# A change to a kernel

A Trainium2 kernel in Tile. Each change is traced through the code before it is run; then its result is given, and at the end why.

## The inputs

From the reference program:

~~~python
D_MODEL = 1024
BATCH = 1
SEQ = 512
DEPTH = 1
HEAD_DIM = 64
N_FOX_HEADS = 8
N_SB_HEADS = 8
FOX_WIDTH = N_FOX_HEADS * HEAD_DIM
SB_WIDTH = N_SB_HEADS * HEAD_DIM
IN_COLS = 3 * FOX_WIDTH + N_FOX_HEADS + 3 * SB_WIDTH + 2 * D_MODEL
D_FF = 2816
CONV_WIDTH = 3
Q_BLOCK = 128
LN_EPS = 1e-5
N_MOD = 6
DEEPNORM_ALPHA = (2.0 * DEPTH) ** 0.25
DEEPNORM_BETA = (8.0 * DEPTH) ** -0.25
ATTN_SCALE = HEAD_DIM ** -0.5
kernel_name = "fox_stickbreak_gated_hybrid_deepnorm_adaln"
_drawn_inputs = setup_inputs
def setup_inputs(seed: int = 0) -> dict:
    key = jax.random.key(seed)
    ks = jax.random.split(key, 17)
    f32 = jnp.float32
    d = D_MODEL
    nrm = lambda k, shape, s: jax.random.normal(k, shape, f32) * s
    return {
        "x": nrm(ks[0], (BATCH, SEQ, d), 1.0),
        "c": nrm(ks[1], (BATCH, d), 1.0),
        "w_ada": nrm(ks[2], (d, N_MOD * d), 0.1 * d ** -0.5),
        "b_ada": nrm(ks[3], (N_MOD * d,), 0.01),
        "w_in": nrm(ks[4], (d, IN_COLS), d ** -0.5),
        "b_forget": jnp.linspace(1.0, 5.0, N_FOX_HEADS, dtype=f32) + nrm(ks[5], (N_FOX_HEADS,), 0.1),
        "w_fox_proj": nrm(ks[6], (FOX_WIDTH, d), FOX_WIDTH ** -0.5),
        "w_sb_proj": nrm(ks[7], (SB_WIDTH, d), SB_WIDTH ** -0.5),
        "w_o": nrm(ks[8], (d, d), DEEPNORM_BETA * d ** -0.5),
        "ln1_g": 1.0 + nrm(ks[9], (d,), 0.02),
        "ln1_b": nrm(ks[10], (d,), 0.02),
        "w_up": nrm(ks[11], (d, 2 * D_FF), d ** -0.5),
        "conv_w": nrm(ks[12], (CONV_WIDTH, 2 * D_FF), CONV_WIDTH ** -0.5),
        "conv_b": nrm(ks[13], (2 * D_FF,), 0.01),
        "w_down": nrm(ks[14], (D_FF, d), DEEPNORM_BETA * D_FF ** -0.5),
        "ln2_g": 1.0 + nrm(ks[15], (d,), 0.02),
        "ln2_b": nrm(ks[16], (d,), 0.02),
    }
def setup_inputs(seed=0):
    import zlib
    import numpy as np
    out = dict(_drawn_inputs(seed))
    spreads = {}
    factors = {'b_ada': 6.635,
     'ln1_g': 2.728,
     'ln1_b': 2.798,
     'conv_b': 8.0,
     'ln2_g': 2.859,
     'ln2_b': 2.858}
    for name, (base, spread) in spreads.items():
        noise = np.random.default_rng([zlib.crc32(name.encode()), seed]).standard_normal(out[name].shape)
        drawn = base * np.exp(spread * noise) if base else spread * noise
        out[name] = __import__('jax').numpy.asarray(drawn.astype(out[name].dtype))
    for name, factor in factors.items():
        out[name] = (out[name] * factor).astype(out[name].dtype)
    return out
~~~

## The kernel

This version passes the check below. Parts that the changes do not touch are left out, as marked.

~~~python
from contextlib import ExitStack
import concourse.bass as bass
import concourse.tile as tile
from concourse import mybir
from concourse.masks import make_identity
from concourse._compat import with_exitstack
F32 = mybir.dt.float32
F32R = mybir.dt.float32r
BF16 = mybir.dt.bfloat16
AF = mybir.ActivationFunctionType
ALU = mybir.AluOpType
AX = mybir.AxisListType
PSUM = bass.MemoryType.PSUM
P = 128
T = 512
D = 1024
KT = D // P
NB = T // P
DFF = 2816
FT = DFF // P
FP = FT // 2
H = T // 2
NH = 8
ALPHA = 2.0 ** 0.25
EPS = 1e-5
NEG = -1.0e30
W1C = 904
NG = 5
# ... lines 29 to 58 stand in the diff
    st0 = ExitStack()
    early = st0.enter_context(tc.tile_pool(name="early", bufs=1))
    cnt = [0]
    def nm(s):
        cnt[0] += 1
        return f"{s}_{cnt[0]}"
    def bank():
        return pp.tile([P, 512], F32, name=nm("ps"), tag="ps")
    def paced(start, after):
        d = mybir.DependencyInfo(mybir.DependencyClass.Sync, mybir.DependencyReason.DATA)
        tc.add_manual_dep(start.ins, after.ins.name, d, reason="paced")
    def const(shape, dt, s):
        return cons.tile(shape, dt, name=s, tag=s)
    def fl(ap):
        return ap.bitcast(F32)
    def hi_of(o, i, scale=1.0):
        S.activation(o, i, AF.Copy, scale=scale)
    def lo_of(o, i, hi):
        return V.tensor_tensor(o, i, fl(hi), ALU.subtract)
# ... lines 78 to 80 left out
    S.dma_start(cbc[:, 0:512], crow[:, 0:512].broadcast_to([P, 512]))
    cTs = const([P, KT], F32, "cTs")
    bcols = const([P, 4, KT], F32, "bcols")
    bcd = S.dma_start(bcols, bcol)
# ... lines 85 to 88 left out
    G.memset(ones, 1.0)
    sgt = const([P, 1], F32, "sgt")
    with tc.issue_after(bcd.ins):
        S.activation(sgt, ones[:, 0:1], AF.Sigmoid)
# ... lines 93 to 98 left out
    G.memset(zerob, 0.0)
    mska = const([P, P], BF16, "mska")
    G.affine_select(mska, zerob, pattern=[[-1, P]], compare_op=ALU.is_ge, fill=NEG, base=0, channel_multiplier=1)
    dg = const([P, 512], F32, "dg")
    G.memset(dg[:, 0:384], 0.0)
    G.tensor_copy(dg[:, 384:512], ident)
# ... lines 105 to 107 left out
    def z(dt, s, shape=(P, 512)):
        return zp.tile(list(shape), dt, name=nm(s), tag="z", bufs=NZ)
    def mm3(ps, wh, wl, ah, al, first, last):
        PE.matmul(ps, wh, ah, start=first, stop=False)
        PE.matmul(ps, wh, al, start=False, stop=False)
        return PE.matmul(ps, wl, ah, start=False, stop=last)
    items = []
    state = {"load": 0, "proc": 0}
    def add_item(src, proc, cols=1024):
        items.append([src, proc, cols, None, None])
        return len(items) - 1
    def weights(i, ahead=AHEAD):
        while state["load"] < min(len(items), i + LOADS):
            it = items[state["load"]]
            it[3] = stg.tile([P, 1024], F32, name=nm("raw"), tag="raw", bufs=LOADS)
            c = 0
            for src in it[0] if isinstance(it[0], list) else [it[0]]:
                w = src.shape[-1]
                nc.sync.dma_start(it[3][:, c : c + w], src)
                c += w
            state["load"] += 1
            while state["proc"] <= state["load"] - LOADS:
                process()
        while state["proc"] < min(len(items), i + 1 + ahead):
            process()
        return items[i][4]
    def process():
        it = items[state["proc"]]
        if state["proc"] < EARLY:
            with tc.issue_after(state["k" if state["proc"] else "after"].ins):
# ... lines 138 to 140 left out
        state["proc"] += 1
    def split_proc(r, cols=1024):
        h = stg.tile([P, 1024], F32R, name=nm("wh"), tag="wh", bufs=WBUFS)
        l = stg.tile([P, 1024], F32R, name=nm("wl"), tag="wl", bufs=WBUFS)
        state["hi"] = S.activation(h[:, 0:cols], r[:, 0:cols], AF.Copy)
        lo_of(l[:, 0:cols], r[:, 0:cols], h[:, 0:cols])
        return h, l
    uh, ul, w1s, mods = [], [], [], []
    grp = [bank() for _ in range(8)]
    pend = {}
    fpad = early.tile([P, KT, P], F32R, name="fpad", tag="fpad")
    G.memset(fl(fpad), 0.0)
    PE.matmul(grp[0], ones[0:1, :], cbr, start=True, stop=True)
    S.activation(cbc[:, 512:1024], grp[0], AF.Copy)
    for n in range(WARM):
        PE.matmul(grp[5], warm[:, 0:P], warm, start=True, stop=True)
    def mod_sum(w, col, wt, c, e):
        o = modr[:, w, col, e : e + 1]
        return V.scalar_tensor_tensor(wt[:, c], wt[:, c], 1.0, cbc[:, c], ALU.mult, ALU.mult, accum_out=o)
    def mod_col(w, col, wt):
        mod_sum(w, col, wt, slice(0, D), 0)
        b, o = bcols[:, w, col : col + 1], modc[:, w, col : col + 1]
        return V.tensor_tensor(o, modr[:, w, col, 0:1], b, ALU.add)
    def first_load(j):
        wa = [early.tile([P, D], F32, name=nm("wa"), tag="wa", bufs=5) for _ in range(2)]
        r = stg.tile([P, 1024], F32, name=nm("raw"), tag="raw", bufs=LOADS)
        xt = z(F32, "xt")
        if j == 0:
            for e in range(2):
                c = slice(e * 512, (e + 1) * 512)
# ... lines 171 to 184 left out
    def first_acc(j):
        wa = pend[j][0]
        if j == 0:
            for e in range(2):
                for q in range(2):
                    s = mod_sum(q, j, wa[q], slice(e * 512, (e + 1) * 512), e)
            with tc.issue_after(s.ins):
                for q in (1, 3):
                    V.tensor_scalar_add(bcols[:, q, :], bcols[:, q, :], 1.0)
            for q in range(2):
                raw = modr[:, q, j, :]
                state["modc"] = V.scalar_tensor_tensor(modc[:, q, j : j + 1], raw[:, 0:1], raw[:, 1:2], bcols[:, q, j : j + 1], ALU.add, ALU.add)
        else:
            mod_col(0, j, wa[0])
            state["modc"] = mod_col(1, j, wa[1])
    def first_split(j):
        r = pend[j][2]
        h = stg.tile([P, 1024], F32R, name=nm("wh"), tag="wh", bufs=WBUFS)
        l = stg.tile([P, 1024], F32R, name=nm("wl"), tag="wl", bufs=WBUFS)
        hi_of(h[:, 0:W1C if j else 384], r[:, 0:W1C if j else 384])
        pend[j][2:] = [h, l, r]
    def first_pad(j):
        h, l, r = pend[j][2:]
        if j == 0:
            hi_of(h[:, 384:W1C], r[:, 384:W1C])
            c = slice(384, W1C)
            lo_of(l[:, c], r[:, c], h[:, c])
        f = slice(W1C - NH, W1C)
        hi_of(fpad[:, j, 0:NH], r[:, f])
        lo_of(fpad[:, j, 64 : 64 + NH], r[:, f], h[:, f])
    def first_mod(j):
# ... lines 216 to 218 left out
        u = state["u"] = S.activation(a, xt, AF.Identity, bias=sh, scale=sc)
        if j:
            h, l, r = pend[j][2:]
            with tc.issue_after(state["modc"].ins):
                state["after"] = lo_of(l[:, 0:W1C], r[:, 0:W1C], h[:, 0:W1C])
            with tc.issue_after(u.ins):
                u = state["u"] = S.activation(xt, xt, AF.Identity, bias=sh, scale=sc)
            with tc.issue_after(state["after"].ins):
                state["after"] = lo_of(b, xt, a)
        else:
            h, l, r = pend[j][2:]
            ts = V.tensor_scalar(xt, xt, sc, sh, ALU.mult, ALU.add)
            with tc.issue_after(ts.ins):
                ts = lo_of(l[:, 0:384], r[:, 0:384], h[:, 0:384])
            with tc.issue_after(ts.ins):
                state["after"] = lo_of(b, xt, a)
        with tc.issue_after(u.ins), tc.issue_after(state["after"].ins):
            first_pad(j)
        uh.append(a)
        ul.append(b)
    def first_ops(j, g):
# ... lines 240 to 243 left out
        c = slice(g * P, (g + 1) * P)
        return [(h[:, c], a), (l[:, c], a), (h[:, c], b)]
    def first_mm(j, gs):
        ops = [(g, n, m) for g in gs for n, m in enumerate(first_ops(j, g))]
        if j < KT - 1:
            ops.sort(key=lambda o: o[1] + 3 * (o[0] == 7))
        for g, n, (w, u) in ops:
            PE.matmul(grp[g], w, u, start=j == 0 and n == 0, stop=j == KT - 1 and n == (1 if g == 7 else 2))
# ... lines 252 to 256 left out
    for j in range(KT):
        if j + 2 < KT:
            first_load(j + 2)
        if j + 1 < KT:
            with tc.issue_after(state["u"].ins):
                first_split(j + 1)
            with tc.issue_after(state["after"].ins):
# ... lines 264 to 278 left out
    for e in ptc:
        for t in e:
            G.memset(fl(t[:, 0:128]), 0.0)
    s2t = [att.tile([68, 512], F32R, name=f"s2_{i}", tag=f"s2_{i}") for i in range(4)]
    m2t = [att.tile([68, 512], F32R, name=f"m2_{i}", tag=f"m2_{i}") for i in range(4)]
    for t in s2t:
        G.memset(fl(t[64:68, :]), 1.0)
        G.memset(fl(t[64:66, :]), -1.0)
    for t in m2t:
        G.memset(fl(t[64:68, :]), 0.0)
    chi = att.tile([NH, 2, 512], F32R, name="chi", tag="chi")
    fq = [z(F32, "fq", (NH, 512)) for i in range(2)]
    def forget_evac():
        S.activation(fq[0], grp[7][64 : 64 + NH, :], AF.Copy)
        V.scalar_tensor_tensor(fq[1], grp[7][0:NH, :], bfs, fq[0], ALU.add, ALU.add)
    def forget(after):
        with tc.issue_after(after.ins):
# ... lines 296 to 306 left out
    gated = []
# ... lines 308 to 321 left out
    def q_evac(br, p, ps):
        for hh in range(2):
            h = 2 * p + hh
            r = slice(64 * hh, 64 * hh + 64)
            s1 = z(F32R, "s1")
            hi_of(s1[0:64, :], ps[r, :], 0.125)
            d = hd.setdefault((br, h), {})
            d["s1"] = s1
            if br == 0:
                s2 = s2t[slot_free(idx(br, h))]
                hi_of(s2[0:64, :], ps[r, :], 0.125)
# ... lines 333 to 335 left out
        for hh in range(2):
            r = slice(64 * hh, 64 * hh + 64)
            s1 = hd[(br, 2 * p + hh)]["s1"]
            V.scalar_tensor_tensor(s1[64:128, :], ps[r, :], 0.125, fl(s1[0:64, :]), ALU.mult, ALU.subtract)
    def k_evac(br, p, ps):
        for hh in range(2):
            h = 2 * p + hh
            r = slice(64 * hh, 64 * hh + 64)
            m1 = z(F32R, "m1")
            hi_of(m1[0:64, :], ps[r, :])
            hi_of(m1[64:128, :], ps[r, :])
            d = hd.setdefault((br, h), {})
            d["m1"], d["m2"] = m1, m2t[slot_free(idx(br, h))]
        for hh in range(2):
            r = slice(64 * hh, 64 * hh + 64)
            d = hd[(br, 2 * p + hh)]
            state["k"] = lo_of(d["m2"][0:64, :], ps[r, :], d["m1"][0:64, :])
    def v_evac(br, j, half, ps):
        vv = z(F32R, "vv")
        v3 = vv.rearrange("s (p q d) -> s p q d", q=4, d=64)
        p3 = ps[:, half * 256 : (half + 1) * 256].rearrange("s (p q d) -> s p q d", q=2, d=64)
        hi_of(v3[:, :, 0::3, :], p3)
        lo_of(v3[:, :, 1:3, :], p3, v3[:, :, 0::3, :])
        vt[(br, j, half)] = vv
# ... lines 360 to 363 left out
    def v_proc(r):
        h, l = split_proc(r)
        items[vfi[0]].append(state["hi"])
        return h, l
    def vgroup(br, q, n):
        if q == 0:
            vbk[br] = [bank() for _ in range(NB)]
        ps = vbk[br]
        h, l = weights(n)
        kj = [(k, j) for k in (2 * q, 2 * q + 1) for j in range(NB)]
        if q == 3:
            kj.sort(key=lambda t: t[1])
        for k, j in kj:
            c = slice((k % 2) * 512, (k % 2 + 1) * 512)
            tb = slice(j * P, (j + 1) * P)
            PE.matmul(ps[j], uh[k][:, tb], h[:, c], start=k == 0, stop=False)
            PE.matmul(ps[j], uh[k][:, tb], l[:, c], start=False, stop=False)
            PE.matmul(ps[j], ul[k][:, tb], h[:, c], start=False, stop=k == KT - 1)
            if k == KT - 1:
                for half in range(2):
                    v_evac(br, j, half, ps[j])
            yield 3
    def proj(n, after):
        ps = bank()
        h, l = weights(n)
        for k in range(KT):
            c = slice(k * P, (k + 1) * P)
            mm3(ps, h[:, c], l[:, c], uh[k], ul[k], k == 0, k == KT - 1)
            yield 3
        after(ps)
    def stage_a(br, h):
        d = hd[(br, h)]
        bk = [bank(), bank(), bank()]
        def scores(i):
            b, o = OFS[i]
            w = max(256, (i + 1) * P)
            tb = slice(i * P, (i + 1) * P)
            PE.matmul(bk[b][:, o : o + w], d["s1"][:, tb], d["m1"][:, 0:w], start=True, stop=False)
            PE.matmul(bk[b][:, o : o + w], d["s2"][0:68, tb], d["m2"][0:68, 0:w], start=False, stop=br == 1)
        def mask(i):
            b, o = OFS[i]
            if br == 0:
                PE.matmul(bk[b][:, o + i * P : o + i * P + P], identb, mska, start=False, stop=True)
# ... lines 407 to 415 left out
        if br == 0:
            sm = att.tile([P, 12], F32, name=nm("sm"), tag="sm", bufs=3)
            for i in (0, 2, 1, 3):
                b, o = OFS[i]
                c = slice(o, o + (i + 1) * P)
                V.tensor_reduce(sm[:, i : i + 1], bk[b][:, c], AX.X, ALU.max, negate=True)
                S.activation(pt[b][:, c], bk[b][:, c], AF.Exp, bias=sm[:, i : i + 1], accum_out=sm[:, 4 + i : 5 + i])
            V.reciprocal(sm[:, 8:12], sm[:, 4:8])
            for i in (0, 2, 1, 3):
                b, o = OFS[i]
                c = slice(o, o + (i + 1) * P)
                V.tensor_scalar_mul(pt[b][:, c], pt[b][:, c], sm[:, 8 + i : 9 + i])
        else:
            for b in (0, 2, 1):
                w = SEG[b][-1][1]
                om = z(F32, "om")
                S.activation(om[:, 0:w], bk[b][:, 0:w], AF.Sigmoid, scale=-1.0)
                d["last"] = S.activation(pt[b][:, 0:w], bk[b][:, 0:w], AF.Sigmoid)
                G.memset(pt[b][:, SEG[b][0][1] - 1 : w : 384], 0.0)
                for s, e in SEG[b]:
                    d0 = om[:, s + 1 : e][:, ::-1]
                    V.tensor_tensor_scan(d0, d0, dg[:, 513 - (e - s) : 512][:, ::-1], 0.0, ALU.mult, ALU.max)
                    G.tensor_tensor(pt[b][:, s : e - 1], pt[b][:, s : e - 1], om[:, s + 1 : e], ALU.mult)
        d["pt"] = pt
        scored.add(idx(br, h))
        if br == 0 and h + 4 < NH:
            decay_rows(h + 4)
        if br == 1 and h >= 4 and gated:
            decay_rows(h - 4)
    TRL = (((0, 0), (0, 1), (0, 2), (0, 3)), ((1, 1), (1, 2), (1, 3)), ((3, 3), (2, 2), (2, 3)))
    def stage_b(br, h):
# ... lines 447 to 450 left out
        for e, lst in enumerate(TRL):
            bk = bank()
            w = len(lst) * P
            for q, (j, i) in enumerate(lst):
                b, o = OFS[i]
                PE.transpose(bk[:, q * P : (q + 1) * P], pt[b][:, o + j * P : o + (j + 1) * P], ident)
# ... lines 457 to 460 left out
            hi_of(ph[:, o : o + w], bk[:, 0:w])
            lo_of(pl[:, o : o + w], bk[:, 0:w], ph[:, o : o + w])
            d["ph"].append(ph)
            d["pl"].append(pl)
    AVL = ((0, 0, 0, 0, 512), (1, 1, 0, 128, 384), (2, 2, 256, 256, 256), (3, 2, 0, 256, 256))
    yf, yh, yl = {}, {}, {}
    def stage_c(br, h):
        d = hd.pop((br, h))
        ps = bank()
        for a, src in enumerate((d["ph"], d["pl"])):
            for j, e, so, to, w in AVL:
                PE.matmul(ps[:, to : to + w], v_part(br, h, j), src[e][:, so : so + w], start=a == 0 and j == 0, stop=a == 1 and j == 3)
# ... lines 473 to 476 left out
        a, b = (slice(0, 64), slice(64, 128)) if h % 2 == 0 else (slice(64, 128), slice(0, 64))
        S.activation(tmp[a, :], ps[b, :], AF.Copy)
        V.tensor_tensor(yf[p][a, :], ps[a, :], tmp[a, :], ALU.add)
        if h % 2 == 1:
            yh[p], yl[p] = z(F32R, "yh"), z(F32R, "yl")
            hi_of(yh[p], yf[p])
            lo_of(yl[p], yf[p], yh[p])
# ... lines 484 to 489 left out
    def ada_proc(n):
        def f(r):
            if 8 <= n < 24:
                mod_col(2 + (n - 8) // 8, n % 8, r)
                return
            g, q = n // 4, n % 4
            if q == 0:
                ada_st[g] = z(F32, "ac2")
                V.tensor_scalar_mul(ada_st[g], r[:, 0:512], cTs[:, 0:1])
            acc = ada_st[g]
            for e in range(2):
                k = 2 * q + e
                if k > 0:
                    V.scalar_tensor_tensor(acc, r[:, e * 512 : (e + 1) * 512], cTs[:, k : k + 1], acc, ALU.mult, ALU.add)
        return f
    def ada_split(g, n):
        weights(n, 0)
        acc = ada_st[g]
        ah, al = z(F32R, "ach"), z(F32R, "acl")
        hi_of(ah, acc)
        lo_of(al, acc, ah)
        ada_st[g] = ah, al
        yield 0
    def ada_sum(g):
        ah, al = ada_st.pop(g)
        ps = bank()
# ... lines 516 to 518 left out
        PE.matmul(ps, onesr, ah, start=True, stop=False)
        PE.matmul(ps, onesr, al, start=False, stop=True)
        t = gt[i][:, (g % 2) * 512 : (g % 2 + 1) * 512]
        V.scalar_tensor_tensor(t, ps, 1.0, t, ALU.add, ALU.add)
        yield 4
    sg, ma, wps = {}, {}, {}
    def gate_after(br, j):
        def f(ps):
            sg[(br, j)] = z(F32, "sg")
            S.activation(sg[(br, j)], ps, AF.Sigmoid)
        return f
    def bproj(br, j, n, after):
        ps = bank()
        h, l = weights(n)
        for q in range(4):
            c = slice(((j % 2) * 4 + q) * P, ((j % 2) * 4 + q + 1) * P)
            mm3(ps, h[:, c], l[:, c], yh[(br, q)], yl[(br, q)], q == 0, q == 3)
            yield 3
        m = sg.pop((br, j))
        V.tensor_tensor(m, ps, m, ALU.mult)
        after(m)
    woh, wol = [], []
    def wo_proc(r):
        G.tensor_tensor(r, r, gt[0], ALU.mult)
        h = [z(F32R, "woh") for _ in range(2)]
        l = [z(F32R, "wol") for _ in range(2)]
        for e in range(2):
            c = slice(e * 512, (e + 1) * 512)
            hi_of(h[e], r[:, c])
            lo_of(l[e], r[:, c], h[e])
        woh.append(h)
        wol.append(l)
    def scale_proc(q):
        def f(r):
            V.tensor_tensor(r[:, 0:512], r[:, 0:512], gt[1][:, 512:1024], ALU.mult)
            G.dma_start(wgt[q], r[:, 0:512])
        return f
    def wdc_proc(r):
        h = [z(F32R, "wdh") for _ in range(2)]
# ... lines 558 to 564 stand in the diff
        def f(r):
            return split_proc(r, cols)
        return f
    stream, sums = [], []
    adas = [0]
    skip = [0]
    def add_ada(n=1):
        for _ in range(n):
            if skip[0]:
                skip[0] -= 1
            elif adas[0] < 24:
                add_item(wa1[adas[0]], ada_proc(adas[0]))
                adas[0] += 1
                if adas[0] in (4, 8):
                    stream.append((ada_split, (adas[0] // 4 - 1, len(items) - 1)))
                    sums.append([len(stream) + 3, adas[0] // 4 - 1])
    marks = {}
    seq = PAIRS
    def add_proj(n, after):
        stream.append((proj, (add_item(wct[TILES.index(n)], split_proc), after)))
        flush_sum(len(stream))
    def flush_sum(n):
        if sums and n >= sums[0][0]:
            stream.append((ada_sum, (sums.pop(0)[1],)))
    wpi = {}
    def add_bproj(br, j, after):
        if j % 2 == 0:
            wpi[br] = add_item(wp[br, j // 2], split_proc)
        stream.append((bproj, (br, j, wpi[br], after)))
# ... lines 594 to 600 left out
    def add_values(br, ada):
        for j in range(4):
            late = br == 0 and j == 2
            n = add_item(wv[br, j], v_proc if late else split_proc)
            if late:
                vfi.append(n)
            stream.append((vgroup, (br, j, n)))
# ... lines 608 to 616 left out
    add_gate(1, gb.pop(0))
    add_pair(3)
    add_gate(1, gb.pop(0))
# ... lines 620 to 622 left out
    add_gate(1, gb.pop(0))
# ... lines 624 to 626 left out
    for p, nb in (6, 3), (7, 5):
        add_pair(p)
        for _ in range(nb):
            j = bj.pop(0)
            add_bproj(1, j, lambda m, j=j: ma.__setitem__(j, m))
    mh, ml = [], []
    def merge(j):
        def f(m):
            G.tensor_tensor(m, m, ma[j], ALU.add)
            a, b = z(F32R, "mh"), z(F32R, "ml")
            hi_of(a, m)
            lo_of(b, m, a)
            mh.append(a)
            ml.append(b)
        return f
    wos = [0]
    def add_wo():
        if wos[0] < KT:
            add_item(wo[wos[0]], wo_proc)
# ... lines 646 to 660 left out
    last_wo = len(items) - 1
# ... lines 662 to 679 left out
    gate_after(1, 0)(grp[2])
    q_evac(1, 0, grp[0])
    k_evac(1, 0, grp[1])
    forget_evac()
    fill(6)
    stage_a(1, 0)
    for j in range(1, NG):
        gate_after(1, j)(grp[2 + j])
    fill(18)
    stage_a(1, 1)
# ... lines 690 to 707 stand in the diff
        f1, f2, f3 = FILL[n // 8]
        if n + 2 < 16:
            if n == 6:
                fill_to(marks["vf"])
                forget(items[vfi[0]][5])
            if n % 2 == 0:
                fill_to(marks[(n // 2 + 1, "k")])
            last = hd[heads[n + 1]].get("last")
            stage_a(*heads[n + 2])
        fill(f1)
# ... lines 718 to 736 left out
    nc.sync.dma_start(lnc, lncol)
    gm = const([P, KT], F32, "gm")
    bm = const([P, KT], F32, "bm")
    V.scalar_tensor_tensor(gm, lnc[:, 0, :], -0.5, modc[:, 3, :], ALU.mult, ALU.mult)
    V.tensor_tensor(bm, lnc[:, 1, :], modc[:, 3, :], ALU.mult)
    V.tensor_tensor(bm, bm, modc[:, 2, :], ALU.add)
    epsc = const([P, 1], F32, "epsc")
    G.memset(epsc, EPS)
    def ln_stats(st):
        mv = cons.tile([P, 8], F32, name=nm("mv"), tag="mv", bufs=2)
        V.bn_aggr(mv[:, 0:2], st)
        v, s, y, t = mv[:, 2:3], mv[:, 3:4], mv[:, 4:5], mv[:, 5:6]
        S.activation(s, mv[:, 1:2], AF.Sqrt, bias=epsc)
        V.tensor_scalar_add(v, mv[:, 1:2], EPS)
        V.reciprocal(y, s)
        V.scalar_tensor_tensor(t, y, y, v, ALU.mult, ALU.mult)
        V.scalar_tensor_tensor(y, t, -3.0, y, ALU.add, ALU.mult)
        return mv[:, 0:1], y
    def ln_row(n):
        t = [z(F32, "lnr") for _ in range(2)]
        for e in range(2):
# ... lines 758 to 767 stand in the diff
    x1 = []
    lnr = []
    o_st = {}
    def o_mm(i, ks):
        tb = slice(i * P, (i + 1) * P)
        if i not in o_st:
            xn = [z(F32, "xn") for _ in range(2)]
            for e in range(2):
                nc.sync.dma_start(xn[e], x[tb, e * 512 : (e + 1) * 512])
            o_st[i] = xn, [bank(), bank()]
        ps2 = o_st[i][1]
        for e in range(2):
            for k in ks:
                PE.matmul(ps2[e], mh[k][:, tb], woh[k][e], start=k == 0, stop=False)
                PE.matmul(ps2[e], mh[k][:, tb], wol[k][e], start=False, stop=False)
                PE.matmul(ps2[e], ml[k][:, tb], woh[k][e], start=False, stop=k == KT - 1)
    def o_norm(i):
        xn, ps2 = o_st.pop(i)
        st = cons.tile([P, 2, 6], F32, name=nm("st"), tag="st", bufs=2)
        for e in range(2):
            ps = ps2[e]
            V.scalar_tensor_tensor(xn[e], xn[e], ALPHA, ps, ALU.mult, ALU.add)
            V.bn_stats(st[:, e, :], xn[e])
        mu, rs = ln_stats(st)
        for e in range(2):
            V.tensor_scalar(xn[e], xn[e], mu, rs, ALU.subtract, ALU.mult)
        x1.append(xn)
    def o_turn(i):
        tb = slice(i * P, (i + 1) * P)
        xn = x1[i]
        pts = [bank(), bank()]
        ufs = [z(F32, "uf2"), z(F32, "uf2")]
        for e in range(2):
            for q in range(4):
                PE.transpose(pts[e][:, q * P : (q + 1) * P], xn[e][:, q * P : (q + 1) * P], ident)
        for q in range(4):
            c = slice(q * P, (q + 1) * P)
            S.activation(ufs[0][:, c], pts[0][:, c], AF.Identity, bias=bm[:, q : q + 1], scale=gm[:, q : q + 1])
            V.tensor_scalar(ufs[1][:, c], pts[1][:, c], gm[:, q + 4 : q + 5], bm[:, q + 4 : q + 5], ALU.mult, ALU.add)
        for e in range(2):
            uf = ufs[e].rearrange("p (a b) -> p a b", b=P)
            hi_of(u2h[:, 4 * e : 4 * e + 4, tb], uf)
            lo_of(u2l[:, 4 * e : 4 * e + 4, tb], uf, u2h[:, 4 * e : 4 * e + 4, tb])
# ... lines 811 to 848 stand in the diff
            m = mm3(ps[:, ts], h[:, c], l[:, c], u2h[:, k, ts], u2l[:, k, ts], k == 0, k == KT - 1)
        return m
    weights(last_wo, 0)
    for ks in (range(CUT), range(CUT, KT)):
        for i in range(2):
            o_mm(i, ks)
            if ks[-1] == KT - 1:
                o_norm(i)
    for i in range(2, NB):
        o_mm(i, range(KT))
        o_norm(i)
        for t in ((0, 1), (2,))[i - 2]:
            o_turn(t)
    weights(wui[0], 0)
    bks = [bank() for n in range(NSPLIT)]
    for n in range(NSPLIT):
        wt = weights(wui[n], 1 if n + 1 < NSPLIT else 0)
# ... lines 866 to 894 stand in the diff
            h, l = items[wui[n]][4]
            ps = bks[n]
# ... lines 897 to 930 stand in the diff
                hs = []
                next(work)
# ... lines 933 to 1007 stand in the diff
    def tail(i, st, pieces, eng):
        tb = slice(i * P, (i + 1) * P)
        mu, rs = ln_stats(st[:, 0 : len(pieces), :])
        for e, c0, c1 in pieces:
            c = slice(e * 512 + c0, e * 512 + c1)
            v = r[i][e][:, c0:c1]
            V.scalar_tensor_tensor(v, v, mu, lnr[0][:, c], ALU.subtract, ALU.mult)
        for e, c0, c1 in pieces:
            c = slice(e * 512 + c0, e * 512 + c1)
            v = r[i][e][:, c0:c1]
            V.scalar_tensor_tensor(v, v, rs, lnr[1][:, c], ALU.mult, ALU.add)
            eng.dma_start(out[tb, c], v)
    for n, k in enumerate(dci):
        w = weights(k)
# ... lines 1022 to 1042 stand in the diff
        for e in range(2):
# ... lines 1044 to 1061 stand in the diff
        pieces = [(0, 0, 512), (1, 0, 512)] if i == 0 else [(0, 0, 512), (1, 0, 256), (1, 256, 512)]
# ... lines 1063 to 1071 stand in the diff
            else:
                gated(2 + i, 0, p1[i], ps)
            V.bn_stats(st[:, n, :], v)
        tail(2 + i, st, pieces, nc.sync)
def _pack(inputs):
    import numpy as np
    a = {k: np.ascontiguousarray(v) for k, v in inputs.items()}
    c = np.ascontiguousarray
    w_in, w_ada = a["w_in"], a["w_ada"]
    wk = w_ada.reshape(KT, P, 6, D)
    r = {}
    r["xT"] = c(a["x"][0].T)
    r["x"] = a["x"][0]
    r["cT"] = c(a["c"][0].reshape(KT, P).T)
    r["crow"] = a["c"]
    wt = c(w_ada.T).reshape(6, KT, P, D)
    r["wa0"] = c(wt[0:2].transpose(1, 0, 2, 3))
    kf = wk[:, :, [2, 5]].reshape(4, 2, P, 2, 2, 512).transpose(3, 4, 0, 2, 1, 5).reshape(2, 8, P, D)
    r["wa1"] = c(np.concatenate([kf[0], wt[3], wt[4], kf[1]], axis=0))
# ... lines 1091 to 1093 left out
    def col(kind, n):
# ... lines 1095 to 1097 left out
        return 1544 * br + 512 * "qkv".index(kind) + p * P
    first = [w_in[:, s : s + P] for s in [col("q", 0), col("k", 0)] + [col("sb", j) for j in range(NG)]]
    cols = np.concatenate(first + [w_in[:, 1536:1544]], axis=1)
    r["w1"] = c(cols.reshape(KT, P, W1C))
    wv = np.stack([w_in[:, 1024:1536], w_in[:, 2568:3080]])
    r["wv"] = c(wv.reshape(2, 4, 2, P, 512).transpose(0, 1, 3, 2, 4).reshape(2, 4, P, D))
    starts = [col(*t) for t in TILES]
    r["wct"] = c(np.stack([w_in[:, s : s + P].reshape(KT, P, P).transpose(1, 0, 2).reshape(P, D) for s in starts]))
    r["bf"] = c(a["b_forget"].reshape(NH, 1))
    wpj = np.stack([a["w_fox_proj"], a["w_sb_proj"]]).reshape(2, 4, P, 4, 2, P)
    r["wp"] = c(wpj.transpose(0, 3, 2, 4, 1, 5).reshape(2, 4, P, D))
    r["wo"] = c(a["w_o"].reshape(KT, P, D))
    r["lncol"] = c(np.stack([a["ln1_g"].reshape(KT, P), a["ln1_b"].reshape(KT, P)]).transpose(2, 0, 1))
    r["lnrow"] = c(np.stack([a["ln1_g"], a["ln1_b"], a["ln2_g"], a["ln2_b"]]))
    wu = a["w_up"].reshape(KT, P, 2, FT, P)
    r["wup"] = c(wu.transpose(3, 2, 1, 0, 4).reshape(2 * FT, P, D))
    cwb = np.concatenate([a["conv_w"], a["conv_b"][None]], axis=0).reshape(4, 2, FT, P)
# ... lines 1115 to 1125 stand in the diff
    from concourse.bass_utils import run_bass_kernel_spmd as _run
    nc = _bacc.Bacc("TRN2", target_bir_lowering=False, num_devices=1)
    packed = _pack(inputs)
    arrays, args = {}, []
    for n in _NAMES:
        v = packed[n]
        arrays[f"in_{n}"] = v
        args.append(nc.dram_tensor(f"in_{n}", v.shape, mybir.dt.from_np(v.dtype), kind="ExternalInput").ap())
    o = nc.dram_tensor("out_0", (T, D), F32, kind="ExternalOutput").ap()
    with _tile.TileContext(nc) as tc:
        layer_kernel(tc, o, *args)
    r = _run(nc, [arrays], core_ids=[0])
    return r.results[0]["out_0"].reshape(1, T, D)
~~~

## The check

Each version is built for the chip and then run in the instruction-level simulator with its race detector on. The run must end, and the outputs must be finite and agree with the reference within bounds. A version can fail by a data race, a semaphore race, a deadlock, NaN or inf, wrong values, a read of memory that it has not written, or a refusal by the build. The simulator fills memory that was never written with NaN and refuses most reads of bytes that still belong to an earlier tile. Tile gives a tile its slot at its first write; tiles of one tag take their slots in the order in which the code first writes them, while other ready work may be reordered; a deadlock over slots is found when the kernel is built. The race detector takes semaphore waits and drains, with what follows from them, as order. Queue order serves between TensorE's matmuls and transposes, except in the row-tile case below; on another engine it does not order a compute instruction's write after an earlier compute instruction's read, whatever the distance. It also counts as data races, when nothing orders them, two engines on one PSUM bank and 32-partition quadrant, reads included; two matmuls from different row tiles of one tiling mode into one bank and quadrant; and two Pool instructions in which different Q7 cores both read or both write the same 16 partitions, the cores being counted from each operand's start partition. A wait on an engine's compute instruction covers its earlier compute instructions. Most reads of SBUF or PSUM bytes last written under another tensor's name are refused, padding included.

## Change 1, to the kernel above

~~~diff
--- before.py
+++ after.py
@@ -29,30 +29,25 @@
 PAIRS = [(1, p) for p in range(4)] + [(0, p) for p in range(4)]
 TILES = [(c, p) for p in range(1, 8) for c in "qk"]
 TILES += [("sb", j) for j in range(NG, KT)] + [("fox", j) for j in range(KT)]
-NZ = 60
-LOADS = 4
+NZ = 58
+LOADS = 5
 WBUFS = 3
 AHEAD = 2
 NSPLIT = 3
 LATE = 6
-STAY = 6
 EARLY = 2
 WARM = 14
 CUT = 5
 FILL = (15, 18, 18), (11, 11, 11)
 @with_exitstack
 def layer_kernel(ctx: ExitStack, tc: tile.TileContext, out, xT, x, cT, crow, wa0, wa1, bcol, bgt, w1, wct, wv, bf,
-                 wp, wo, lncol, lnrow, wup, cwb, wdp, wdc):
+                 wp, wo, lncol, lnrow, wup, cwb, wdp):
     nc = tc.nc
     ctx.enter_context(tc.manual_schedule(engines={nc.sync.engine}))
     V, S, G, PE = nc.vector, nc.scalar, nc.gpsimd, nc.tensor
     cons = ctx.enter_context(tc.tile_pool(name="cons", bufs=1))
-    w31 = [tc.dram_tile([P, 1024], F32, name=f"w31_{p}") for p in range(FP)]
-    w24 = [tc.dram_tile([P, 1024], F32, name=f"w24_{p}") for p in range(FP)]
-    wt2, wt4 = [t[:, 0:512] for t in w24], [t[:, 512:1024] for t in w24]
+    t13 = [tc.dram_tile([P, 1024], F32, name=f"t13_{p}") for p in range(FP)]
     wgt = [tc.dram_tile([P, 512], F32, name=f"wgt_{q}") for q in range(LATE)]
-    kept = [[tc.dram_tile([P, 512], F32, name=f"kept{p}_{i}") for i in range(3)] for p in range(FP - STAY)]
-    x1d = [[tc.dram_tile([P, 512], F32, name=f"x1d{i}_{e}") for e in range(2)] for i in range(NB)]
     stg = ctx.enter_context(tc.tile_pool(name="stg", bufs=1))
     pp = ctx.enter_context(tc.tile_pool(name="pp", bufs=8, space=PSUM))
     zp = ctx.enter_context(tc.tile_pool(name="zp", bufs=1))
@@ -558,7 +553,7 @@
         l = [z(F32R, "wdl") for _ in range(2)]
         for e in range(2):
             c = slice(e * 512, (e + 1) * 512)
-            hi_of(h[e], r[:, c])
+            state["last"] = S.activation(h[e], r[:, c], AF.Copy)
             lo_of(l[e], r[:, c], h[e])
         return h, l
     def split_cols(cols):
@@ -690,18 +685,6 @@
     fill(48)
     stage_b(1, 0)
     fill(48)
-    def down_copy(n):
-        if 0 <= n < 2 * FP:
-            p, e = n // 2, n % 2
-            with tc.issue_after(state["hi"].ins):
-                S.dma_start((w31, w24)[e][p], wdp[p][:, e * 1024 : (e + 1) * 1024])
-    def down_sum(n, after):
-        if n < FP:
-            paced(G.dma_start(w31[n], wdp[n][:, 2048:3072], accum_op=ALU.add), after)
-        if 0 <= n - 1 < FP:
-            paced(G.dma_start(wt2[n - 1], w31[n - 1][:, 0:512], accum_op=ALU.add), after)
-        if 0 <= n - 2 < FP:
-            paced(G.dma_start(wt4[n - 2], wt2[n - 2], accum_op=ALU.add), after)
     heads = [(br, 2 * p + e) for br, p in seq for e in range(2)]
     last = hd[heads[1]]['last']
     for n, (b, h) in enumerate(heads):
@@ -758,10 +741,10 @@
             nc.sync.dma_start(t[e], lnrow[n : n + 1, e * 512 : (e + 1) * 512].broadcast_to([P, 512]))
         if n % 2 == 0:
             for e in range(2):
-                G.tensor_scalar(t[e], t[e], -0.5 * ALPHA, None, ALU.mult)
+                S.activation(t[e], t[e], AF.Copy, scale=-0.5 * ALPHA)
         else:
             for e in range(2):
-                G.tensor_scalar(t[e], t[e], ALPHA, None, ALU.mult)
+                S.activation(t[e], t[e], AF.Copy, scale=ALPHA)
         return t
     cw = const([P, 2 * FT, 4], F32, "cw")
     nc.sync.dma_start(cw, cwb)
@@ -811,38 +794,54 @@
     def o_x1(i, e):
         if not lnr:
             lnr.extend([ln_row(0), ln_row(1)])
-        G.tensor_tensor(x1[i][e], x1[i][e], lnr[0][e], ALU.mult)
-        G.tensor_tensor(x1[i][e], x1[i][e], lnr[1][e], ALU.add)
-    def o_keep(i, e):
-        nc.sync.dma_start(x1d[i][e], x1[i][e])
-    wui, wai = [], {}
+        V.tensor_tensor(x1[i][e], x1[i][e], lnr[0][e], ALU.mult)
+        V.tensor_tensor(x1[i][e], x1[i][e], lnr[1][e], ALU.add)
+    def pair_proc(k):
+        def f(r):
+            b, d = items[k][4], [r[:, 0:512], r[:, 512:1024]]
+            s = [b[:, 0:512], b[:, 512:1024]]
+            V.tensor_tensor(s[0], s[0], s[1], ALU.add)
+            V.tensor_tensor(s[1], s[1], d[0], ALU.add)
+            V.tensor_tensor(d[0], d[0], s[0], ALU.add)
+            V.tensor_tensor(d[1], d[1], d[0], ALU.add)
+            w = wdc_proc(r)
+            with tc.issue_after(state["last"].ins):
+                S.dma_start(t13[pi.index((k, k + 1))], b)
+            return w
+        return f
+    wui, wai, pi = [], {}, []
+    def add_pair_items(p):
+        k = add_item(wdp[p][:, 0:1024], lambda r: r)
+        pi.append((k, add_item(wdp[p][:, 1024:2048], pair_proc(k))))
     for n in range(2 * FT):
         wui.append(add_item(wup[n], split_proc))
         if n % 4 == 3 and adas[0] < 32:
             add_item(wa1[adas[0]], ada_proc(adas[0]))
             wai[adas[0]] = len(items) - 1
             adas[0] += 1
+        if n >= 6 and n % 4 == 2:
+            add_pair_items((n - 6) // 4)
         if n >= 2 * FT - LATE:
             q = n - 2 * FT + LATE
-            add_item(wdc[FP - LATE + q][:, 1024:1536], scale_proc(q), 512)
-    ai, bi, dci, cli, ci = [], [], [], [], []
+            add_item(wdp[FP - LATE + q][:, 1024:1536], scale_proc(q), 512)
+    ai, dci, cli, ci = [], [], [], []
     def add_late():
         if len(cli) < LATE:
             q = len(cli)
-            cli.append(add_item([wdc[FP - LATE + q][:, 512:1024], wgt[q]], wdc_proc))
+            cli.append(add_item([wgt[q], wdp[FP - LATE + q][:, 1536:2048]], wdc_proc))
     for p in range(FP):
-        ai.append(add_item([wdc[p][:, 0:512], wt2[p]], split_proc))
-    for p in range(FP):
-        bi.append(add_item(w31[p], split_proc))
-        if p in (1, 4, 6, 8, 10):
+        ai.append(add_item([wdp[p][:, 0:512], t13[p][:, 0:512]], split_proc))
+        if p == 0:
+            add_pair_items(FP - 1)
+        if p in (2, 4, 6, 8, 10):
             add_late()
     for p in range(0, FP, 2):
-        ws = [wt4[q] for q in range(p, min(p + 2, FP))]
+        ws = [t13[q][:, 512:1024] for q in range(p, min(p + 2, FP))]
         dci.append(add_item(ws, split_cols(512 * len(ws)), 512 * len(ws)))
         if p == 4:
             add_late()
     for p in range(FP - LATE):
-        ci.append(add_item(wdc[p][:, 512:1536], split_proc))
+        ci.append(add_item(wdp[p][:, 1024:2048], split_proc))
     def up_mm(ps, h, l, ts):
         for k in range(KT):
             c = slice(k * P, (k + 1) * P)
@@ -866,29 +865,41 @@
         up_mm(bks[n], wt[0], wt[1], slice(0, 256))
         if n == NSPLIT - 2:
             o_turn(3)
-    hs, s4s, ops, keeps = [], [], [], []
+    hs, ops, s4s = [], [], []
+    lo, hi = slice(0, H), slice(H, T)
+    top = [slice(i * P, (i + 1) * P) for i in range(2)]
+    bot = [slice(H + i * P, H + (i + 1) * P) for i in range(2)]
     def blocks(e, o):
-        g, s4 = z(F32, "sg1"), z(F32, "sg4")
-        lo, hi = slice(0, H), slice(H, T)
-        oh, ol = z(F32R, "oh"), z(F32R, "ol")
-        hi_of(oh, o)
-        lo_of(ol, o, oh)
-        V.tensor_tensor(g[:, lo], e[:, hi], e[:, lo], ALU.subtract)
-        V.tensor_tensor(g[:, hi], o[:, lo], e[:, lo], ALU.subtract)
-        V.tensor_tensor(e[:, lo], g[:, hi], e[:, hi], ALU.add)
-        V.tensor_tensor(s4[:, lo], o[:, hi], e[:, lo], ALU.subtract)
+        g = z(F32R, "sg1")
+        if len(ops) % 2 == 0:
+            s4s.append(z(F32, "sg4"))
+        s4 = s4s[-1][:, lo if len(ops) % 2 == 0 else hi]
+        ops.append([e, o, g, s4])
+        ef, of, gf = fl(e), fl(o), fl(g)
+        V.tensor_tensor(gf[:, lo], ef[:, hi], ef[:, lo], ALU.subtract)
+        V.tensor_tensor(gf[:, hi], of[:, lo], ef[:, lo], ALU.subtract)
+        V.tensor_tensor(ef[:, lo], gf[:, hi], ef[:, hi], ALU.add)
+        V.tensor_tensor(s4, of[:, hi], ef[:, lo], ALU.subtract)
         yield
-        eh, el, sp = z(F32R, "eh"), z(F32R, "el"), z(F32R, "sp")
-        hi_of(eh, e)
-        lo_of(el, e, eh)
-        hi_of(sp[:, lo], s4[:, lo])
-        lo_of(sp[:, hi], s4[:, lo], sp[:, lo])
-        ops.append([eh, el, g])
-        keeps.append([oh, ol, sp])
+        fh, fo = z(F32R, "fh"), z(F32R, "fo")
+        for d, t in ((lo, ef), (hi, of)):
+            hi_of(fh[:, d], t[:, lo])
+            lo_of(fo[:, d], t[:, lo], fh[:, d])
+        ops[-1] += [fh, fo]
         yield
-    def keep(p):
-        for d, t in zip(kept[p], keeps[p]):
-            nc.sync.dma_start(d, fl(t))
+    def product(ps, ah, al, bh, bl, first, last):
+        PE.matmul(ps, ah, bh, start=first, stop=False)
+        PE.matmul(ps, ah, bl, start=False, stop=False)
+        return PE.matmul(ps, al, bh, start=False, stop=last)
+    yz = []
+    def early_products(p):
+        if p == 0:
+            yz.extend([[bank() for _ in range(2)] for _ in range(2)])
+        h, l = weights(pi[p][1])
+        fh, fo = ops[p].pop(4), ops[p].pop(4)
+        for a, rows in enumerate((top, bot)):
+            for i in range(2):
+                product(yz[a][i], fh[:, rows[i]], fo[:, rows[i]], h[a], l[a], p == 0, p == FP - 1)
     hc = []
     for n in range(2 * FT):
         if n < NSPLIT:
@@ -897,34 +908,29 @@
             up_mm(ps, h, l, slice(256, 512))
         else:
             ps = bank()
-            h, l = weights(wui[n])
-            m = up_mm(ps, h, l, slice(0, 512))
+            h, l = weights(wui[n], max(AHEAD, wui[min(n + 1, 2 * FT - 1)] - wui[n]))
+            up_mm(ps, h, l, slice(0, 512))
             if n % 2 == 0 and 6 <= n < 22:
                 o_x1((n - 6) // 4, n // 2 % 2 == 0)
-            if n % 2 == 0 and 12 <= n < 28:
-                o_keep((n - 12) // 4, n // 2 % 2 == 1)
-            down_copy(n - 4)
-            if 16 <= n < 20 + 2 * FP and n % 2 == 0:
-                down_sum((n - 16) // 2, m)
-            if n % 4 == 0 and 8 <= n < 4 * (FP - STAY) + 8:
-                keep(n // 4 - 2)
+            if n >= 6 and n % 4 == 2:
+                early_products((n - 6) // 4)
             if n in (20, 33):
                 g = 6 if n == 20 else 7
                 list(ada_split(g, wai[4 * g + 3]))
             if n in (22, 34):
                 list(ada_sum(6 if n == 22 else 7))
-        t = z(F32, "cv")
+        hc.append(z(F32R, "cv"))
+        t = fl(hc[-1])
         S.activation(t, ps, AF.Identity, bias=cw[:, n, 3:4], scale=cw[:, n, 2:3])
         V.scalar_tensor_tensor(t[:, 1:], ps[:, 0:511], cw[:, n, 1:2], t[:, 1:], ALU.mult, ALU.add)
         V.scalar_tensor_tensor(t[:, 2:], ps[:, 0:510], cw[:, n, 0:1], t[:, 2:], ALU.mult, ALU.add)
-        hc.append(t)
         if n > 3:
             next(work, None)
         if n % 2 == 1:
             g, v = hc
             hc = []
-            S.activation(g, g, AF.Silu)
-            V.tensor_tensor(g, g, v, ALU.mult)
+            S.activation(fl(g), fl(g), AF.Silu)
+            V.tensor_tensor(fl(g), fl(g), fl(v), ALU.mult)
             hs.append(g)
             if n % 4 == 3:
                 work = blocks(*hs)
@@ -933,75 +939,53 @@
     list(work)
     st3.close()
     fin = ctx.enter_context(tc.tile_pool(name="fin", bufs=1, reuse_waits="tile"))
-    def back(p, i):
-        t = z(F32R, "bk")
-        keeps[p][i] = t
-        return G.dma_start(t, kept[p][i])
     def fine(s):
         return fin.tile([P, 512], F32, name=nm(s), tag="fz", bufs=12)
-    r = [[fine("r") for e in range(2)] for i in range(NB)]
+    r = x1
     g0, g1 = gt[1][:, 0:512], gt[1][:, 512:1024]
-    X, Y = [[bank() for _ in range(2)] for _ in range(2)]
-    top = [slice(i * P, (i + 1) * P) for i in range(2)]
-    bot = [slice(H + i * P, H + (i + 1) * P) for i in range(2)]
-    def product(ps, ah, al, bh, bl, first, last):
-        PE.matmul(ps, ah, bh, start=first, stop=False)
-        PE.matmul(ps, ah, bl, start=False, stop=False)
-        return PE.matmul(ps, al, bh, start=False, stop=last)
     def half(w, e):
         return [t[:, e * 512 : (e + 1) * 512] for t in w]
-    for p in range(FP - STAY):
-        back(p, 0)
-        back(p, 1)
-    for p in range(FP):
-        eh, el = ops[p][0:2]
-        ends = p == 0, p == FP - 1
-        gh, gl = z(F32R, "gh"), z(F32R, "gl")
-        hi_of(gh, ops[p][2])
-        lo_of(gl, ops[p][2], gh)
-        ops[p][2:] = [gh, gl]
-        w = weights(ai[p])
-        for i in range(2):
-            product(X[i], eh[:, bot[i]], el[:, bot[i]], *half(w, 0), *ends)
-        for i in range(2):
-            m = product(Y[i], eh[:, top[i]], el[:, top[i]], *half(w, 1), *ends)
-        if p >= FP - NB:
-            for e in range(2):
-                paced(G.dma_start(r[p - FP][e], x1d[p - FP][e]), m)
-    p1, u2 = [[fine(n) for _ in range(2)] for n in ("p1", "u2")]
     def gated(i, e, t, src, op=ALU.add):
         V.tensor_tensor(t, src, (g0, g1)[e], ALU.mult)
         V.tensor_tensor(r[i][e], r[i][e], t, op)
-    for i in range(2):
-        S.activation(p1[i], X[i], AF.Copy)
-    for i in range(2):
-        V.tensor_tensor(u2[i], p1[i], Y[i], ALU.subtract)
-    Z, W = [[bank() for _ in range(2)] for _ in range(2)]
+    def split_bot(t):
+        hi_of(t[:, lo], fl(t[:, hi]))
+        lo_of(t[:, hi], fl(t[:, hi]), t[:, lo])
+    X, W = [[bank() for _ in range(2)] for _ in range(2)]
     for p in range(FP):
-        gh, gl = ops[p][2:4]
+        e, o, g, s4 = ops[p][0:4]
         ends = p == 0, p == FP - 1
-        w = weights(bi[p])
+        split_bot(e)
+        gh = z(F32R, "gh")
+        hi_of(gh, fl(g))
+        lo_of(g, fl(g), gh)
+        ops[p][2] = gh, g
+        w = weights(ai[p])
         for i in range(2):
-            product(Z[i], gh[:, top[i]], gl[:, top[i]], *half(w, 0), *ends)
+            product(X[i], e[:, top[i]], e[:, bot[i]], *half(w, 0), *ends)
         for i in range(2):
-            m = product(W[i], gh[:, bot[i]], gl[:, bot[i]], *half(w, 1), *ends)
-        if p == 7:
+            m = product(W[i], gh[:, bot[i]], g[:, bot[i]], *half(w, 1), *ends)
+        if p == 0:
+            early_products(FP - 1)
+            y, z2 = [[fine(n) for _ in range(2)] for n in ("y", "z2")]
+            for i in range(2):
+                S.activation(y[i], yz[0][i], AF.Copy)
+                S.activation(z2[i], yz[1][i], AF.Copy)
+        if p == 5:
             lnr = []
             for i in range(2):
                 t = fin.tile([P, D], F32, name=f"ln2_{i}", tag=f"ln2_{i}")
                 paced(G.dma_start(t, lnrow[2 + i : 3 + i, :].broadcast_to([P, D])), m)
                 lnr.append(t)
-        if p in (6, 7):
-            gated(p - 4, 0, p1[p - 6], p1[p - 6])
-    u3, c22 = [[z(F32, n) for _ in range(2)] for n in ("u3", "c22")]
+    p1, u2 = [[fine(n) for _ in range(2)] for n in ("p1", "u2")]
     def change():
         for i in range(2):
-            V.tensor_tensor(u3[i], u2[i], Z1[i], ALU.add)
+            S.activation(p1[i], X1[i], AF.Copy)
         for i in range(2):
-            V.tensor_tensor(c22[i], u3[i], W1[i], ALU.add)
-            V.tensor_tensor(u2[i], u2[i], W1[i], ALU.add)
-    Z1, W1 = Z, W
-    X, Z = [[bank() for _ in range(2)] for _ in range(2)]
+            V.tensor_tensor(u2[i], p1[i], y[i], ALU.subtract)
+            V.tensor_tensor(y[i], u2[i], W1[i], ALU.add)
+    X1, W1 = X, W
+    Z = [bank() for _ in range(2)]
     wc = {}
     def stat_tile():
         return cons.tile([P, 3, 6], F32, name=nm("st"), tag="st3", bufs=2)
@@ -1022,21 +1006,28 @@
         for a in range(2):
             p = 2 * n + a
             if p < FP:
-                oh, ol, sp = keeps[p]
+                gh, g = ops[p][2]
                 for i in range(2):
-                    m = product(Z[i], oh[:, top[i]], ol[:, top[i]], *half(w, a), p == 0, p == FP - 1)
+                    m = product(Z[i], gh[:, top[i]], g[:, top[i]], *half(w, a), p == 0, p == FP - 1)
+                split_bot(ops[p][1])
+                sp = z(F32R, "sp")
+                hi_of(sp[:, lo], ops[p][3])
+                lo_of(sp[:, hi], ops[p][3], sp[:, lo])
+                ops[p][2:] = [sp]
         if n == 0:
-            for p in range(FP - STAY):
-                paced(back(p, 2), m)
-        if n == 1:
             change()
         if n == 2:
-            G.tensor_scalar(lnr[0], lnr[0], -0.5, None, ALU.mult)
+            S.activation(lnr[0], lnr[0], AF.Copy, scale=-0.5)
         if n in (3, 4):
-            gated(n - 3, 1, c22[n - 3], c22[n - 3], ALU.subtract)
-    W = [bank() for _ in range(2)]
+            gated(n - 1, 0, p1[n - 3], p1[n - 3])
+    X, W = [[bank() for _ in range(2)] for _ in range(2)]
+    c22, u3 = [[fine(n) for _ in range(2)] for n in ("c22", "u3")]
     for i in range(2):
-        V.tensor_tensor(u3[i], u3[i], Z[i], ALU.add)
+        V.tensor_tensor(c22[i], y[i], Z[i], ALU.add)
+        V.tensor_tensor(u3[i], u2[i], Z[i], ALU.add)
+    for i in range(2):
+        gated(i, 1, c22[i], c22[i], ALU.subtract)
+        V.tensor_tensor(u3[i], u3[i], z2[i], ALU.add)
         gated(i, 0, u3[i], u3[i])
     def first_rows(i):
         st = stat_tile()
@@ -1044,18 +1035,18 @@
             V.bn_stats(st[:, e, :], r[i][e])
         tail(i, st, [(0, 0, 512), (1, 0, 512)], G)
     for p in range(FP - LATE):
-        oh, ol, sp = keeps[p]
+        o, sp = ops[p][1:3]
         w = weights(ci[p])
         for i in range(2):
-            product(X[i], oh[:, bot[i]], ol[:, bot[i]], *half(w, 0), p == 0, False)
+            product(X[i], o[:, top[i]], o[:, bot[i]], *half(w, 1), p == 0, False)
         for i in range(2):
-            product(W[i], sp[:, top[i]], sp[:, bot[i]], *half(w, 1), p == 0, p == FP - LATE - 1)
+            product(W[i], sp[:, top[i]], sp[:, bot[i]], *half(w, 0), p == 0, p == FP - LATE - 1)
         if p % 2 == 0 and p < 4:
             first_rows(p // 2)
     for q in range(LATE):
         wc[q] = weights(cli[q])
     for i in range(2):
-        V.tensor_tensor(u2[i], W[i], u2[i], ALU.subtract)
+        V.tensor_tensor(u2[i], W[i], y[i], ALU.subtract)
         gated(2 + i, 1, u2[i], u2[i])
     for i in range(2):
         st = stat_tile()
@@ -1063,9 +1054,8 @@
         for n, (e, c0, c1) in enumerate(pieces):
             ps = bank()[:, 0 : c1 - c0] if e else X[i]
             for q in range(LATE):
-                oh, ol, sp = keeps[FP - LATE + q]
-                ah, al = (sp[:, top[i]], sp[:, bot[i]]) if e else (oh[:, bot[i]], ol[:, bot[i]])
-                product(ps, ah, al, wc[q][0][e][:, c0:c1], wc[q][1][e][:, c0:c1], e == 1 and q == 0, q == LATE - 1)
+                t = ops[FP - LATE + q][2 - (e == 0)]
+                product(ps, t[:, top[i]], t[:, bot[i]], wc[q][0][1 - e][:, c0:c1], wc[q][1][1 - e][:, c0:c1], e == 1 and q == 0, q == LATE - 1)
             v = r[2 + i][e][:, c0:c1]
             if e:
                 V.tensor_tensor(v, v, ps, ALU.add)
@@ -1115,11 +1105,10 @@
     r["cwb"] = c(cwb.transpose(3, 2, 1, 0).reshape(P, 2 * FT, 4))
     wd = a["w_down"].reshape(FP, 2, P, 2, 512)
     b11, b12, b21, b22 = [wd[:, m, :, n] for m in range(2) for n in range(2)]
-    r["wdp"] = c(np.concatenate([b12, b11, b11, b21, b22, b12], axis=2))
-    r["wdc"] = c(np.concatenate([b11, b21, b22], axis=2))
+    r["wdp"] = c(np.concatenate([b11, b12, b22, b21], axis=2))
     return r
 _NAMES = ["xT", "x", "cT", "crow", "wa0", "wa1", "bcol", "bgt", "w1", "wct", "wv", "bf", "wp", "wo", "lncol", "lnrow",
-          "wup", "cwb", "wdp", "wdc"]
+          "wup", "cwb", "wdp"]
 def kernel(**inputs):
     import concourse.bacc as _bacc
     import concourse.tile as _tile
~~~

### Trace

1. Hunks in order.
- Constants: `NZ` 58, `LOADS` 5, `STAY` and `wdc` removed; DRAM `t13[p]` replaces `w31`, `w24`, `kept`, `x1d`.
- `wdc_proc` records `state["last"]`.
- `down_copy` and `down_sum` (accumulating DMAs) removed; the copies of `down_copy` were plain.
- `ln_row` scaling moves from G to S; `o_x1` from G to V.
- `pair_proc` and `add_pair_items` added; items re-sourced from `wdp` and `t13`; `bi` removed.
- `blocks` rewritten with `fh`, `fo`, shared `sg4`; `early_products` holds 4 banks `yz`.
- Up loop: larger `ahead`, `cv` tiles become F32R.
- Down phase: `r = x1`, in-place `split_bot`, new bank order, new combinations.
- `wdp` packs `[b11, b12, b22, b21]`, 2048 columns.

2. `pair_proc`. `b` = [B11|B12], `r` = [B22|B21].
- s0 = B11+B12 = t1; s1 = B12+B22 = t3.
- d0 = B22+B11+B12 = t2; d1 = B21+t2 = t4.
- `wdc_proc(r)` gives (h[0], l[0]) = t2 and (h[1], l[1]) = t4; `t13` = [t1|t3].
- `pair_proc(k)` is built with the first item at k and the second at k+1, so `pi.index((k, k + 1))` = p. Processing is lazy and happens after `pi.append`. `items[k][4]` is set in the omitted lines 138 to 140.

3. Activations, with A11 = e.lo, A21 = e.hi, A12 = o.lo, A22 = o.hi.
- g.lo = A21−A11; g.hi = A12−A11; e.lo becomes S = A12−A11+A21; s4 = A22−S.
- `fh` = [hi(S)|hi(A12)], `fo` holds the lows. `early_products` gives y = S·t2 (rows `top`, a=0) and z2 = A12·t4 (rows `bot`, a=1).
- `split_bot(e)` overwrites e.lo only after `fh`/`fo` have taken S. It leaves [hi(A21)|lo(A21)], so X = A21·B11 = p1.
- `ai` = [B11|t1]: W = g.hi·t1 = (A12−A11)(B11+B12). `dci` = t3: Z = (A21−A11)(B12+B22).

4. Do the combinations give the product? Write a, c, d for A11, A12, A21.
- u2 = dB11 − S·t2 = −(c−a)B11 − S(B12+B22).
- y' = u2+W = (c−a)B12 − S(B12+B22) = −dB12 − S·B22.
- c22 = y'+Z = −aB12 − cB22 = −C12, applied by `gated(i, 1, c22[i], c22[i], ALU.subtract)`, which adds C12·g1.
- u3 = u2+Z+z2 = −(c−a)B11 − c(B12+B22) + c(B11+B12+B21+B22) = aB11+cB21 = C11.
- Bottom left: p1 is gated at dci n = 3, 4 into rows `n - 1` = 2, 3. X then accumulates o·`half(w, 1)` = A22·B21 for p 0..4. For the late pairs, `wc[q][.][1 - e]` with e=0 is `wdp[:, 1536:2048]` = B21, and `ops[..][2 - 1]` = o.
- Bottom right: W = s4·B22; W − y' = (A22−S)B22 + dB12 + S·B22 over p 0..4. For late p, −y' supplies dB12 + S·B22, and s4·`wgt` (B22·g1, index 0, `sp` at index 2) is added ungated. The sum is C22.

5. List indices. After `blocks`, ops[p] = [e, o, g, s4, fh, fo]; two `pop(4)` return fh then fo. `ops[p][2] = gh, g` is replaced by `ops[p][2:] = [sp]` after `ops[p][3]` is read. Timing: `blocks` for p=0 starts at n=3, its second stage runs at `next(work, None)` for n=4, and `early_products(0)` runs at n=6. For p=9 the stages are n=39 and 40, use at n=42. For p=10, `list(work)` finishes it before `ai` p=0 calls `early_products(FP - 1)`. Its pair items follow `ai[0]` in the list.

6. In-place V and S operations. `lo_of(g, fl(g), gh)` reads and writes the same elements; `split_bot` writes t.lo on S from t.hi, then t.hi on V. All are accesses to one tile name under Tile's tracking. F32 writes through `fl()` to an F32R tile stand in the passing code only as memsets, like `G.memset(fl(fpad), 0.0)`; every half that a matmul reads is last written as F32R by `hi_of` or `lo_of`. `sg4` has lo written at even p and hi at odd p; p=10 reads only lo.

7. `t13` ordering. The writer `S.dma_start(t13[...], b)` is traced during the up loop for p 0..9; ordering against the sync loads comes from Tile's tracking of the dram tile, as with `wgt`. The question is p=10, whose pair is traced late. Items after `ai[0]`=i: k=i+1, k+1=i+2. `weights(ai[0])` processes up to index i+2, so the write is traced at p=0. The load of `ai[10]` lies more than 10 items later, beyond the load reach i+5. First `t13[0]` read at `ai[0]` was written near n=5.

8. `wgt`. `scale_proc` needs `gt[1][:, 512:1024]`, finished by `ada_sum(7)` at n=34; scale items follow wui[38], processed at n≥36. The first `cli` follows `ai[2]`, after all of q=0's processing.

9. `raw` slots, `LOADS` 5. Item k's raw tile now lives until the store in item k+1's processing. In `weights`, after loading index m, items up to m−4 are processed. At worst, raw m takes the slot of raw m−5. With k = m−5, the load of m is traced before item k+1 = m−4 is processed: the `dma_start` for m comes first, then `while state["proc"] <= state["load"] - LOADS` with load = m+1 processes m−4. Is that a cycle? Load m on the sync queue then waits for release of raw k, which needs pair_proc's V, S work and the S-queue DMA. These need raw k+1 (loaded earlier), four `z` slots and earlier V/S work. Earlier V/S work depends only on items below k+1, all loaded ahead of m. In the usual flow `ahead` has already processed further: at n=5, `weights(wui[5], 2)` reaches wui[5]+2. No instruction traced before the store needs load m.

10. `wh`/`wl` slots, 3 each. `ahead` = max(2, gap to the next wup item). At n=6 the gap is 3 (two pair items, neither using `wh`), so live split tiles are wui[6], wui[7]: 2. At n=38, pair and scale items give a gap of 4, again with wui[38], wui[39] only. At n=43 the reach is scale item and `ai[0]`. In `ai`, ahead 2 gives three split items at most.

11. PSUM, 8 banks. Up loop: `yz` 4 from n=6, plus `ps`, plus `ada_sum`'s bank: 6. `ai` p=0: X and W 4 plus `yz` 4 = 8; `yz` is freed by the copies to y, z2. dci: X1, W1, Z = 6; `change()` at n=0 frees X1, W1. ci: Z freed by c22/u3, X and W 4, later one more bank per piece with e=1.

12. `fz` slots, 12: y, z2, p1, u2, c22, u3 at 2 each = 12 exactly. `r` no longer takes 8, so `fin` is no larger.

13. `z` slots, 58. End of up loop: x1 8, e/o/g 33, sg4 6 = 47, plus fh/fo 2 and pair weights 4 = 53; `lnr` 4 is last read at n=20, ada accumulators end by n=34. At n=42, 43: p 0..9 hold 30+5+8 = 43, new cv 4, fh/fo 2, weights 4 = 53. In `ai`, each p frees e and adds gh; late weights add 4 at p = 2, 4, 6, 8, 10, reached two items early: base 47, +20 = 67? Correcting: e is freed at the end of each trip and gh added, so the base stays 47 with x1 8, gh+g+o 33, sg4 6. Each `cli` item runs `wdc_proc`, taking four `z` tiles held until the final loop over `wc[q]`.

14. Following this count. After cli 0 and 1 (processed near p=1..3): 55. cli 2 follows `ai[6]` and is processed by `weights(ai[5])`: it needs 59, and one more while e and gh of the current trip coexist. The limit is 58. What could free a slot? x1 lives to `tail`; o to ci; g and gh to the dci products; sg4 to dci. These come after `ai` matmuls on TensorE and wait for Z and `ai` completion. By p=10, five cli sets want 67. S writes `hi_of(h[e], ...)` into `z` in code order, so later `gh` tiles of tag `z` queue behind cli 2's tiles; W products for p≥6 need those gh, and dci's frees come after them. One unknown: lines 934 onward print `st3.close()`, and `z` draws from `zp` with `bufs=NZ` as printed at its definition; no printed line redirects it.

15. Does the old code's count confirm the method? Old bi phase: gh, gl 22, keeps 28 (five pairs' o back 10 and six resident 18), eh/el freed by then, with gh/gl freed per trip as late items arrive; x1 outside `z`. That fitted 60 because trips freed two tiles each. The new `ai` loop frees none net.

16. Weighing. Algebra, banks, `fz`, `raw` and `t13` ordering close. The `z` tag needs at least 59 live tiles at the third late item and 67 by p=10 against 58, with every release behind the blocked tiles. The forecast is a slot deadlock found at build.

Verdict before the run: it deadlocks (chance of passing: 22 in 100).

### Result

The version deadlocked.

~~~text
DeadlockException: Deadlock detected!
Tile wh_1170_6392 (needed by I-6394, InstActivation from kernel.py::140) is waiting for a slot of tag 'wh' of pool 'stg' (bufs=3); all of that tag's slots are held by wh_1149_6301, wh_1157_6333, wh_1162_6360.
Tile wdh_1152_6306 (needed by I-6311, InstActivation from kernel.py::556) is waiting for a slot of tag 'z' of pool 'zp' (bufs=58); all of that tag's slots are held by cv_1017_5597, cv_1045_5780, cv_1078_5981, cv_753_4029, cv_795_4243, cv_825_4435, cv_856_4628, cv_887_4821, cv_921_5022, cv_951_5210, cv_982_5399, gh_1093_6048, gh_1110_6118, gh_1116_6146, gh_1120_6170, gh_1129_6205, gh_1133_6229, gh_1142_6268, gh_1146_6292, sg1_1023_5638, sg1_1052_5825, sg1_1085_6026, sg1_762_4077, sg1_801_4284, sg1_831_4476, sg1_862_4669, sg1_893_4862, sg1_927_5063, sg1_957_5251, sg1_988_5440, sg4_1024_5639, sg4 [cut]
Tile raw_1178_6414 (needed by I-6415, InstDMACopy from kernel.py::121) is waiting for a slot of tag 'raw' of pool 'stg' (bufs=5); all of that tag's slots are held by raw_1143_6271, raw_1156_6330, raw_1160_6354, raw_1161_6357, raw_1169_6389.
If the tiles on a line above must be live at the same time, raise bufs= for their tag or give some of them another tag.
  line 1124, in kernel: with _tile.TileContext(nc) as tc:
~~~

## Why change 1 failed

Another version passed the same check. Against the failing version (the hunks that bear on the fault; 5 others are left out):

~~~diff
--- before.py
+++ after.py
@@ -833,12 +833,12 @@
         ai.append(add_item([wdp[p][:, 0:512], t13[p][:, 0:512]], split_proc))
         if p == 0:
             add_pair_items(FP - 1)
-        if p in (2, 4, 6, 8, 10):
+        if p in (3, 7):
             add_late()
     for p in range(0, FP, 2):
         ws = [t13[q][:, 512:1024] for q in range(p, min(p + 2, FP))]
         dci.append(add_item(ws, split_cols(512 * len(ws)), 512 * len(ws)))
-        if p == 4:
+        if p >= 2:
             add_late()
     for p in range(FP - LATE):
         ci.append(add_item(wdp[p][:, 1024:2048], split_proc))
~~~

The fault is a slot cycle on tag `z` (`NZ = 58`). The check states that tiles of one tag are first written in code order; in the code, `wdc_proc` takes four `z` tiles per late item, held until the final loop.

`if p in (2, 4, 6, 8, 10): add_late()` puts five such items in the `ai` loop. Counting `nm`, `wdh_1152` belongs to the fourth, processed by `weights(ai[7])`. The message lists 11 `cv` (likely the o tiles), 8 `gh` and 11 `sg1`. Adding 6 `sg4`, 8 `x1`, 12 late tiles and 2 of the fourth item, likely the cut part, gives 58.

`gh` for p=8 queues behind `wdh_1152`. The W products for p=8..10 therefore never release `wh_1149`, `wh_1157`, `wh_1162`, so `wh_1170` (`dci[0]`) waits, and its Z products would have freed `z` tiles.

The earlier kernel placed five late items in the `bi` loop, where each trip released `gh` and `gl`, with `x1` outside `z` and 60 slots.

The repair's `p in (3, 7)` leaves 47 + 8 = 55 at the loop's end. `p >= 2` puts four items among `dci`, where the failing version had one; the Z products need no new `z` slot and free `gh` and `g` of each p, after which one `sp` is taken. That removes this slot cycle; this hunk alone was not run.

On a chip. The build stops while the instructions are being ordered, so no program exists and nothing reaches a chip.

The trace in hindsight. The forecast was right. Step 14 decided it with the right cause but one item early.

- Step 13, "e is freed at the end of each trip": X products ran ahead; at the stop no e tile is listed, with 8 `gh` written.
- Steps 14 and 16, "it needs 59", "at the third late item": with e6..e8 released early it needs 56 and fits; the fourth item's third tile is the 59th.
- Step 14, "W products for p≥6": p≥8, and the cycle closes through `wh` slots.
- Step 7, "load reach i+5": i+4.

The message settles step 14's doubt: pool `zp`, `bufs=58`. Step 2 rested on left-out lines, steps 6 and 7 on analogy with passing code; this version's values were not run.

To carry over. When a change keeps more tiles resident in a shared tag or lowers its `bufs`, count the live tiles at each prefetched item that holds slots until the end, allowing for releases that run ahead. Then check whether the work that frees slots needs a tile queued behind the blocked one, directly or through another tag.
